# A change to a kernel

A Trainium2 kernel in raw Bass. Each change is traced through the code before it is run; then its result is given, and at the end why.

## The inputs

From the reference program:

~~~python
D_MODEL = 1024
BATCH = 1
SEQ = 512
DEPTH = 2
DEC_BATCH = 8
DEC_SEQ = 1
PAST_LEN = 2048
PAGE_SIZE = 128
N_HEADS = 8
N_KV_HEADS = 2
KV_GROUP = N_HEADS // N_KV_HEADS
ATTN_WIDTH = D_MODEL // 2
HEAD_DIM = ATTN_WIDTH // N_HEADS
ROPE_THETA = 500000.0
N_IDX_HEADS = 8
IDX_DIM = 64
TOPK_MAX = 256
Q_BLOCK = 128
POOL_WINDOWS = (2, 4, 8, 16)
N_POOL_GROUPS = len(POOL_WINDOWS)
POOL_WIDTH = D_MODEL - ATTN_WIDTH
POOL_GROUP_DIM = POOL_WIDTH // N_POOL_GROUPS
POOL_BUF = max(POOL_WINDOWS) - 1
D_FF = 2816
CONV_WIDTH = 3
RMS_EPS = 1e-6
SPLIT_SIZES = (ATTN_WIDTH, N_KV_HEADS * HEAD_DIM, N_KV_HEADS * HEAD_DIM,
               N_IDX_HEADS * IDX_DIM, IDX_DIM, N_IDX_HEADS, POOL_WIDTH)
IN_WIDTH = sum(SPLIT_SIZES)
kernel_name = "hymba_dsa_pool_convffn_step"
_drawn_inputs = setup_inputs
def setup_inputs(seed: int = 0) -> dict:
    key = jax.random.key(seed)
    ks = jax.random.split(key, 24)
    n_pages = PAST_LEN // PAGE_SIZE
    n_phys = (DEC_BATCH * n_pages * 5) // 4
    f32 = jnp.float32
    nrm = lambda k, shape, s=1.0: jax.random.normal(k, shape, f32) * s
    gain = lambda k: 1.0 + 0.05 * jax.random.normal(k, (DEPTH, D_MODEL), f32)
    page_table = jax.random.permutation(ks[7], n_phys)[:DEC_BATCH * n_pages].reshape(DEC_BATCH, n_pages).astype(jnp.int32)
    return {
        'x_prompt': nrm(ks[0], (BATCH, SEQ, D_MODEL)),
        'x_sample': nrm(ks[1], (DEC_BATCH, DEC_SEQ, D_MODEL)),
        'cache_k': nrm(ks[2], (DEPTH, n_phys, PAGE_SIZE, N_KV_HEADS, HEAD_DIM)),
        'cache_v': nrm(ks[3], (DEPTH, n_phys, PAGE_SIZE, N_KV_HEADS, HEAD_DIM)),
        'cache_idx_k': nrm(ks[4], (DEPTH, n_phys, PAGE_SIZE, IDX_DIM)),
        'state_pool': nrm(ks[5], (DEPTH, DEC_BATCH, POOL_BUF, POOL_WIDTH)),
        'state_conv': nrm(ks[6], (DEPTH, DEC_BATCH, CONV_WIDTH - 1, D_FF)),
        'page_table': page_table,
        'g_pre_mix': gain(ks[8]),
        'w_in': nrm(ks[9], (DEPTH, D_MODEL, IN_WIDTH), D_MODEL ** -0.5),
        'w_pool': nrm(ks[10], (DEPTH, N_POOL_GROUPS, POOL_GROUP_DIM, POOL_GROUP_DIM), POOL_GROUP_DIM ** -0.5),
        'pool_scale': 1.0 + 0.1 * nrm(ks[11], (DEPTH, POOL_WIDTH)),
        'w_out': nrm(ks[12], (DEPTH, D_MODEL, D_MODEL), D_MODEL ** -0.5),
        'g_post_mix': gain(ks[13]),
        'g_pre_ffn': gain(ks[14]),
        'w_gate': nrm(ks[15], (DEPTH, D_MODEL, D_FF), D_MODEL ** -0.5),
        'w_val': nrm(ks[16], (DEPTH, D_MODEL, D_FF), D_MODEL ** -0.5),
        'conv_w': nrm(ks[17], (DEPTH, CONV_WIDTH, D_FF), 0.5),
        'conv_b': nrm(ks[18], (DEPTH, D_FF), 0.02),
        'w_down': nrm(ks[19], (DEPTH, D_FF, D_MODEL), D_FF ** -0.5),
        'g_post_ffn': gain(ks[20]),
    }
def setup_inputs(seed=0):
    import zlib
    import numpy as np
    out = dict(_drawn_inputs(seed))
    spreads = {}
    factors = {'conv_b': 2.801}
    for name, (base, spread) in spreads.items():
        noise = np.random.default_rng([zlib.crc32(name.encode()), seed]).standard_normal(out[name].shape)
        drawn = base * np.exp(spread * noise) if base else spread * noise
        out[name] = __import__('jax').numpy.asarray(drawn.astype(out[name].dtype))
    for name, factor in factors.items():
        out[name] = (out[name] * factor).astype(out[name].dtype)
    return out
~~~

## The kernel

This version passes the check below. Parts that the changes do not touch are left out, as marked.

~~~python
from contextlib import ExitStack
import numpy as np
import concourse.bass as bass
from concourse import mybir
F32 = mybir.dt.float32
BF16 = mybir.dt.bfloat16
I32 = mybir.dt.int32
ALU = mybir.AluOpType
ACT = mybir.ActivationFunctionType
AX = mybir.AxisListType
P = 128
D_MODEL, SEQ, DEPTH, NB = 1024, 512, 2, 8
PAST, PAGE = 2048, 128
N_PHYS = 160
N_HEADS, HD = 8, 64
TOPK_P, TOPK_S = 128, 256
WINDOWS = (2, 4, 8, 16)
POOL_BUF = 15
D_FF = 2816
EPS = 1e-6
ROPE_THETA = 500000.0
Q0, K0, V0, QI0, KI0, XP0, IN_WIDTH = 0, 512, 640, 768, 1280, 1352, 1864
KD = D_MODEL // P
NF = D_FF // P
TOK = SEQ + NB
HT = TOK // 2
NT = SEQ // P
NPG = PAST // PAGE
NPP = NPG // 2
KVW = 328
NEG = -3.0e38
TAKEN = -3.3e38
KEYS_BEFORE = {1: 0, 2: 256, 3: 640}
KEYS_ALL = 1152
_CONST = [("ident", P), ("ones", P), ("cosT", TOK), ("sinT", TOK), ("cosN", 40), ("sinN", 40), ("rot", P),
# ... lines 36 to 42 left out
NCONST = _n
def constants():
    c = np.zeros((P, NCONST), np.float32)
    def put(name, a, rows=P):
        lo, hi = CO[name]
        c[:rows, lo:hi] = a
# ... lines 49 to 55 left out
    ct, st, rot = np.ones((P, TOK)), np.zeros((P, TOK)), np.zeros((P, P))
# ... lines 57 to 91 left out
    lo, hi = CO["bits"]
# ... lines 93 to 96 left out
QI_T, XP_T, Q_T, PM_T, WO_T, GV_T = 0, 4, 8, 12, 16, 24
DN_T = GV_T + 2 * NF
TILES = DN_T + KD
EVAC_GATE = 24
EVAC_DN = EVAC_GATE + NF
EVACS = EVAC_DN + KD
C_WO, C_GV = 8, 12
C_DN = C_GV + NF
CHUNKS = C_DN + KD
CHUNK_DMAS = {0: 3, 1: 1, 2: 1, 3: 1, 4: 1, 5: 4, 6: 4, 7: 1, 8: 3, 9: 3, 10: 3, 11: 3}
def dmas_before(c):
    return sum(CHUNK_DMAS.get(i, 2 if i < C_DN else 1) for i in range(c % 2, c + 1, 2))
SLOT_DMAS = (dmas_before(CHUNKS - 2), dmas_before(CHUNKS - 1))
UNITS = NT * N_HEADS
BITS = 31
def build(nc, A, O, scratch):
    ctx = ExitStack()
    class Signal:
        def __init__(self, name, per):
            self.sem, self.per = ctx.enter_context(nc.semaphore(name)), per
        def __call__(self, rnd, n):
            return self.sem, rnd * self.per + n
    class Steps(Signal):
        def begin(self, rnd):
            self.rnd, self.n = rnd, 0
        def add(self, ins):
            ins.then_inc(self.sem, 1)
            self.n += 1
        def last(self):
            return self(self.rnd, self.n)
        def end(self):
            assert self.n == self.per, (self.sem, self.n)
    with ctx:
        def sb(name, shape, dt=F32):
            return ctx.enter_context(nc.sbuf_tensor(name, shape, dt))
        C = sb("C", [P, NCONST])
        def const(name, rows=P):
            lo, hi = CO[name]
            return C[0:rows, lo:hi]
# ... lines 136 to 142 left out
        W = sb("W", [P, 2, NF * P])
        vec_rows = sb("vec_rows", [P, P])
        V = sb("V", [P, P])
# ... lines 146 to 148 left out
        NAT = sb("NAT", [P, 5, KVW])
# ... lines 150 to 152 left out
        WI = sb("WI", [P, 5, 8])
        QQ = sb("QQ", [P, 8 * TOK])
        qiT = QQ[:, 0:4 * TOK].rearrange("p (k t) -> p k t", k=4)
        qT = QQ[:, 4 * TOK:].rearrange("p (k t) -> p k t", k=4)
        conv_rows = QQ[0:16, 0:D_FF]
        QZ = sb("QZ", [P, 2, TOK])
        SQ = sb("SQ", [P, 4, TOK])
        RB = SQ[:, :, 0:SEQ]
        SQ0 = SQ[:, 0, :]
        ix = SQ0[0:16, 0:256].rearrange("p (w b i) -> p w b i", w=2, b=NB)
        ixf = SQ0[0:16, 256:384].rearrange("p (b i) -> p b i", b=NB)
        ixi = SQ0[0:16, 384:512].bitcast(I32).rearrange("p (b i) -> p b i", b=NB)
        sc2 = SQ[:, 1, 0:P]
        pT2 = SQ[:, 1, P:2 * P].rearrange("p (t c) -> p t c", t=2)
        QC = sb("QC", [P, 2, TOK])
        TS = sb("TS", [P, TOK])
        rstd = sb("rstd", [P, TOK])
        SEL = sb("SEL", [P, 3 * KEYS_ALL])
        SCT, WK, NOT = (SEL[:, i * KEYS_ALL:(i + 1) * KEYS_ALL] for i in range(3))
        M8 = sb("M8", [P, 8])
        XPb = sb("XPb", [P, 4, POOL_BUF + SEQ])
        XS = sb("XS", [P, 4, NB])
        G = SEL[:, 0:2 * 522].rearrange("p (a t) -> p a t", a=2)
        CV = SEL[:, 1044:1044 + 2 * TOK].rearrange("p (a t) -> p a t", a=2)
        GE = SEL[:, 2084:2084 + 2 * TOK].rearrange("p (a t) -> p a t", a=2)
        CVO = QQ[32:42, 0:D_FF]
        POUT, POUT2 = QZ[0:15, 0, 0:512], QZ[0:NB, 1, 0:512]
        S, S2, J, J2, SA, PA = (yR[0:64, 6144 + 257 * i:6401 + 257 * i] for i in range(6))
        posI = yR[:, 7686:8070].bitcast(I32).rearrange("p (a c) -> p a c", a=3)
        IK = yR[:, 0:64 * P].rearrange("p (j d) -> p j d", j=64)
        KG = yR[:, 0:16 * P].rearrange("p (j d) -> p j d", j=16)
        VG = yR[:, 2048:4096].rearrange("p (j d) -> p j d", j=16)
        KTS = yR[:, 4096:6144].rearrange("p (j d) -> p j d", j=16)
        DIFF = yR[:, 8192:8192 + 4 * TOK].rearrange("p (g t) -> p g t", g=4)
        OA = yR[:, 8192:9216].bitcast(BF16).rearrange("p (c i) -> p c i", i=16)
        OB = yR[:, 9216:11264].bitcast(BF16).rearrange("p (c w i) -> p c w i", w=2, i=16)
        LA = moR[:, 0:4 * 527].rearrange("p (g t) -> p g t", g=4)
        LB = moR[:, 2108:2108 + 3 * 527].rearrange("p (g t) -> p g t", g=3)
        KIS = moR[:, 0:1024].rearrange("p (a t) -> p a t", a=2)
        SW = moR[:, 1024:2048]
        ARS = moR[:, 0:1024].rearrange("p (a t) -> p a t", a=2)
        ARP = moR[:, 1024:3072].rearrange("p (a t) -> p a t", a=4)
        ART = moR[:, 3072:4096].rearrange("p (a t) -> p a t", a=2)
        att = sb("att", [P, 4, 4])
        PT = sb("PT", [P, NB, NPG], I32)
# ... lines 198 to 210 left out
        IDX = sb("IDX", [P, NB, 2], I32)
# ... lines 212 to 215 left out
        ps = ctx.enter_context(nc.psum_tensor("ps", [P, 8, 512], F32))
        def main(g):
            return ps[:, 2 * (g % 2):2 * (g % 2) + 2, 0:HT]
        def halves(ap):
            return ap.rearrange("p (f t) -> p f t", f=2)
# ... lines 221 to 242 left out
        evac = Signal("evac", EVACS)
# ... lines 244 to 251 left out
        sel_ready = Signal("sel_ready", 3)
# ... lines 253 to 260 left out
        sT_mm = Signal("sT_mm", 2)
        sT_ev = Signal("sT_ev", 1)
# ... lines 263 to 311 left out
        passed = {e.engine: Signal(f"passed{i}", 0) for i, e in
                  enumerate((nc.sync, nc.gpsimd, nc.tensor, nc.scalar, nc.vector))}
        ffn_step = Steps("ffn_step", 4)
        pool_step = Signal("pool_step", 1)
        def gain(a, k):
            return V[:, 8 * a + k:8 * a + k + 1]
        G_PRE_MIX, G_POST_MIX, G_PRE_FFN, G_POST_FFN = range(4)
        def wslot(c):
            return W[:, c % 2, :]
        def pair_w(c):
            return wslot(c)[:, 0:2048].rearrange("p (k n) -> p k n", k=KD)
        x_rows = yR[:, 0:NT * D_MODEL].rearrange("p (t d) -> p t d", t=NT)
        xs_rows = yR[0:NB, 4096:4096 + D_MODEL]
        def wait_alone(eng, sem, value):
            eng.wait_ge(sem, value)
            eng.sem_inc(passed[eng.engine].sem, 1)
        block = ctx.enter_context(nc.Block())
        @block.sync
        def _(sp):
            sp.dma_start(C[:, :], A["consts"]).then_inc(const_in.sem, 16)
            sp.dma_start(PT[:, :, :].rearrange("p b j -> p (b j)"),
                         A["page_table"].rearrange("b j -> (b j)").partition_broadcast(P)).then_inc(const_in.sem, 16)
            sp.dma_start(x_rows, A["x_prompt"][0].rearrange("(t p) d -> p t d", p=P)).then_inc(x_in.sem, 16)
            sp.dma_start(xs_rows, A["x_sample"][:, 0, :]).then_inc(x_in.sem, 16)
            def layer(l):
                w_in = A["w_in"][l].rearrange("(k p) n -> p k n", p=P)
                def load(c):
                    s = w_in_slot[c % 2].sem
                    if c == 0:
                        d = wslot(0)[:, 0:KD * KVW].rearrange("p (k n) -> p k n", k=KD)
                        sp.dma_start(d[:, :, 0:128], w_in[:, :, K0:K0 + 128]).then_inc(s, 16)
                        sp.dma_start(d[:, :, 128:200], w_in[:, :, KI0:KI0 + 72]).then_inc(s, 16)
                        sp.dma_start(d[:, :, 200:328], w_in[:, :, V0:V0 + 128]).then_inc(s, 16)
# ... lines 345 to 418 left out
                def gate_value(i, slot):
                    d = W[:, slot, 0:2048].rearrange("p (a k n) -> p a k n", a=2, k=KD)
                    for a, name in enumerate(("w_gate", "w_val")):
                        sp.dma_start(d[:, a], A[name][l].rearrange("(k p) (i n) -> p k i n", p=P, n=P)[:, :, i, :]
                                     ).then_inc(w_in_slot[slot].sem, 16)
# ... lines 424 to 450 left out
        def _(gp):
# ... lines 452 to 456 left out
            def cos_part(l, j):
                wait_alone(gp, *evac(l, (QI_T if j < 4 else Q_T - 4) + j + 1))
                if j >= 2:
                    wait_alone(gp, *rope_done(l, j - 1))
                nc.gpsimd.tensor_tensor(QC[:, j % 2, :], QZ[:, j % 2, :], const("cosT"), ALU.mult
                                        ).then_inc(qc_ready.sem, 1)
            def add_updates(l, at):
                for k in range(KD):
                    wait_alone(gp, *upd(l, at + k + 1))
                    nc.gpsimd.tensor_tensor(xT[:, k, :], xT[:, k, :], mo[:, k, :], ALU.add
                                            ).then_inc(x_ready.sem, 1)
            def layer(l):
# ... lines 469 to 476 left out
                for j in range(4):
                    cos_part(l, j)
                wait_alone(gp, *evac(l, Q_T))
                wait_alone(gp, *stok_ready(l, 2))
                wait_alone(gp, *sdot_mm(l, 17))
# ... lines 482 to 514 left out
        def _(pe):
# ... lines 516 to 526 left out
            def squares(l, n, k):
                for f in range(2):
                    last = mm(ps[:, 4 + f, 0:HT], ones, SQ[:, k % 4, f * HT:(f + 1) * HT],
                              start=(k == 0), stop=(k == KD - 1))
                last.then_inc(sq_used.sem, 1)
            def arrived(l, c):
                pe.wait_ge(*w_in_slot[c % 2](l, 16 * dmas_before(c)))
            def product(g, lhsT, rhs, nk, extras=None, before=None):
                for k in range(nk):
                    if before:
                        before(k)
                    for f in range(2):
                        last = mm(ps[:, 2 * (g % 2) + f, 0:HT], lhsT(k), rhs[:, k, f * HT:(f + 1) * HT],
                                  start=(k == 0), stop=(k == nk - 1))
                    if extras and k % 2 == 1 and k < nk - 1:
                        extras.pop(0)()
                last.then_inc(tile_done.sem, 1)
                if extras:
                    extras.pop(0)()
            def layer(l):
# ... lines 547 to 561 left out
                for t in range(5):
                    m, bank = (P, t) if t < NT else (NB, 6)
                    pe.wait_ge(*(evac(l, 0) if t < NT else prep_ev(l, 3)))
                    for k in range(KD):
                        if t == 0:
# ... lines 567 to 569 left out
                    last.then_inc(kv_mm.sem, 1)
                def tile8(g, c, u, rhs=hT, **kw):
                    product(g, lambda k: pair_w(c)[:, k, u * P:(u + 1) * P], rhs, KD, **kw)
                def partner(j):
                    pe.wait_ge(*evac(l, (QI_T if j < 4 else Q_T - 4) + j + 1))
                    if j == 0:
                        pe.wait_ge(*kv_ev(l, 5))
                        pe.wait_ge(*kt_ev(l, 4))
                    elif j == 4:
                        pe.wait_ge(*sw_used(l, 8))
                    else:
                        pe.wait_ge(*rot_used(l, j))
                    for f in range(2):
                        last = mm(ps[:, 6 + f, 0:HT], const("rot"), QZ[:, j % 2, f * HT:(f + 1) * HT],
                                  start=True, stop=True)
                    last.then_inc(rot_mm.sem, 1)
                for j in range(4):
                    if j % 2 == 0:
                        arrived(l, 1 + j // 2)
                    pe.wait_ge(*(kv_ev(l, 2 + 2 * j) if j < 2 else evac(l, j - 1)))
                    tile8(QI_T + j, 1 + j // 2, j % 2)
                    if j == 1:
# ... lines 592 to 606 left out
                for d in range(24):
# ... lines 608 to 614 left out
                    mm(ps[:, 4 + d % 2, 0:P * (t + 1)], qiT[rows, h // 2, t * P:(t + 1) * P],
                       kiT[rows, 0:P * (t + 1)], start=True, stop=True).then_inc(dot_mm.sem, 1)
                pe.wait_ge(*rot_used(l, 4))
                mm(ps[:, 6, 0:32], const("swap"), qiT[:, 0:4, SEQ:TOK], start=True, stop=True
                   ).then_inc(qib_mm.sem, 1)
                pe.wait_ge(*wd_ready(l, 1))
                mm(ps[:, 7, 0:64], ones[0:8, :], wdiag[:, :, :].rearrange("p b h -> p (b h)"),
                   start=True, stop=True).then_inc(qib_mm.sem, 1)
                def page_products(g):
                    pe.wait_ge(*pg_ev(l, g + 1))
                    for i in range(4):
                        q = 4 * g + i
                        last = mm(ps[:, 6 + q // 32, 16 * (q % 32):16 * (q % 32) + 16],
                                  KIS[:, g % 2, i * P:(i + 1) * P], qib[:, q // NPP, :], start=True, stop=True)
                    last.then_inc(sdot_mm.sem, 1)
                pe.wait_ge(*pages_in(l, 16 * 64))
                for g in range(16):
                    pe.wait_ge(*(dot_relu(l, 23 + g) if g < 2 else pg_ev(l, g - 1)))
                    for i in range(4):
                        last = turn(ps[:, 4 + g % 2, i * P:(i + 1) * P], IK[:, 4 * g + i, :], ident)
                    last.then_inc(pg_mm.sem, 1)
                    if g == 1:
                        pe.wait_ge(*qib_ev(l, 5))
                    if g >= 1:
                        page_products(g - 1)
                page_products(15)
                mm(ps[0:NB, 4, 0:64], kiT[0:64, SEQ:TOK], qib[0:64, :, 0:8], start=True, stop=True
                   ).then_inc(sdot_mm.sem, 1)
                for j in range(4):
                    if j % 2 == 0:
                        arrived(l, 3 + j // 2)
                    pe.wait_ge(*evac(l, XP_T + j - 1))
                    tile8(XP_T + j, 3 + j // 2, j % 2)
                def scores_turned():
                    wait_alone(pe, *stok_ready(l, 2))
                    for e in range(2):
                        last = turn(ps[0:64, 4, e * P:(e + 1) * P], sTok[:, e:P:2], ident)
                    last.then_inc(sT_mm.sem, 1)
                    mm(ps[0:64, 5, 0:1], const("newrow", 8), snew[:, :], start=True, stop=True
                       ).then_inc(sT_mm.sem, 1)
                def count(s):
                    def go():
                        wait_alone(pe, *cnt_ready(l, s + 1))
                        mm(ps[0:64, 4 + s % 2, 300:301], const("same", 64), (cntB if s % 2 else cntA),
                           start=True, stop=True).then_inc(cnt_mm.sem, 1)
                    return go
                extras = [scores_turned] + [count(s) for s in range(1 + BITS)]
                for j in range(4):
                    if j % 2 == 0:
                        arrived(l, 5 + j // 2)
                    pe.wait_ge(*evac(l, Q_T + j - 1))
                    tile8(Q_T + j, 5 + j // 2, j % 2, extras=extras)
                    if j >= 1:
                        partner(3 + j)
                partner(7)
                pe.wait_ge(*rot_used(l, 8))
                for g in range(4):
                    turn(ps[0:15, 6, g * P:(g + 1) * P], XPb[:, g, 512:527], ident)
                for g in range(4):
                    last = turn(ps[0:NB, 7, g * P:(g + 1) * P], XS[:, g, :], ident)
                last.then_inc(pout_mm.sem, 1)
                arrived(l, 7)
                wp = wslot(7)[:, 0:512].rearrange("p (g d) -> p g d", g=4)
                for g in range(4):
                    pe.wait_ge(*evac(l, PM_T + g - 1))
                    pe.wait_ge(*diff_ready(l, 2 * g + 2))
                    for f in range(2):
                        last = mm(ps[:, 2 * (g % 2) + f, 0:HT], wp[:, g, :], DIFF[:, g, f * HT:(f + 1) * HT],
                                  start=True, stop=True)
                    last.then_inc(tile_done.sem, 1)
                    for _ in range(3):
                        if extras:
                            extras.pop(0)()
                while extras:
                    extras.pop(0)()
                def pick_a():
                    wait_alone(pe, *pick_ready(l, 2))
                    wait_alone(pe, *evac(l, WO_T))
                    mm(ps[0:64, 3, 0:1], const("same", 64), cntA, start=True, stop=True).then_inc(pick_mm.sem, 1)
                    mm(ps[0:64, 3, 1:2], const("below", 64), cntB, start=True, stop=True).then_inc(pick_mm.sem, 1)
                def pick_b():
                    wait_alone(pe, *pick_ready(l, 3))
                    mm(ps[0:64, 3, 2:3], const("below", 64), cntA, start=True, stop=True).then_inc(pick_mm.sem, 1)
                    mm(ps[0:64, 3, 3:4], const("newto", 64), J[:, 256:257], start=True, stop=True
                       ).then_inc(pick_mm.sem, 1)
                def pick_c():
                    wait_alone(pe, *pick_ready(l, 4))
                    for g in range(2):
                        last = turn(ps[:, 3, P + 64 * g:P + 64 * g + 64], S2[:, g * P:(g + 1) * P],
                                    ident[0:64, 0:64])
                    last.then_inc(pos_mm.sem, 1)
                def pick_d():
                    wait_alone(pe, *hot_ready(l, 1))
                    for b in range(NB):
                        for g in range(2):
                            for pp in range(NPP):
                                c = 64 * g + NPP * b + pp
                                last = mm(ps[0:16, 3, 256 + 32 * b:288 + 32 * b], OA[:, c, :],
                                          OB[:, c, :, :].rearrange("p w i -> p (w i)"),
                                          start=(g == 0 and pp == 0), stop=(g == 1 and pp == NPP - 1))
                    last.then_inc(list_mm.sem, 1)
                picks = {1: pick_a, 3: pick_b, 5: pick_c, 9: pick_d}
                def scores(i):
                    t, h = divmod(i, N_HEADS)
                    rows = slice(64 * (h // 4), 64 * (h // 4) + 64)
                    if i == 0:
                        pe.wait_ge(*rope_done(l, 8))
                        pe.wait_ge(*evac(l, WO_T))
                    if i >= 3:
                        pe.wait_ge(*qk_used(l, i - 2))
                    mm(ps[:, i % 3, 0:P * (t + 1)], qT[rows, h % 4, t * P:(t + 1) * P],
                       kT[rows, 0:P * (t + 1)], start=True, stop=True).then_inc(qk_mm.sem, 1)
                def turn_probs(i):
                    t = i // N_HEADS
                    pe.wait_ge(*prob_ready(l, i + 1))
                    if i >= 2:
                        pe.wait_ge(*pt_ev(l, i - 1))
                    for kt in range(t + 1):
                        last = turn(ps[:, 4 + i % 2, kt * P:(kt + 1) * P], ARP[:, i % 4, kt * P:(kt + 1) * P], ident)
                    last.then_inc(pt_mm.sem, 1)
# ... lines 735 to 773 left out
                mm(ps[0:64, 3, 400:408], qb[:, :, :].rearrange("p b h -> p (b h)"), kT[:, SEQ:TOK],
                   start=True, stop=True).then_inc(qs_mm.sem, 1)
                wait_alone(pe, *sp_ready(l, 2))
                for t in range(2):
# ... lines 778 to 792 left out
                for m in range(KD):
                    if m % 2 == 0:
                        arrived(l, C_WO + m // 2)
                    if m >= 2:
                        pe.wait_ge(*evac(l, WO_T + m - 1))
                        squares(l, 1, m - 2)
                    tile8(WO_T + m, C_WO + m // 2, m % 2)
                for k in (6, 7):
                    pe.wait_ge(*evac(l, WO_T + k + 1))
                    squares(l, 1, k)
                for k in range(KD):
                    pe.wait_ge(*sq_ready(l, KD + k + 1))
                    squares(l, 2, k)
                def gate_value(i, r, u, first):
# ... lines 807 to 809 left out
                    def h_there(k):
                        pe.wait_ge(*h_ready(l, KD + k + 1))
                    pe.wait_ge(*evac(l, i + EVAC_GATE))
                    product(0, lambda k: w[:, 0, k, :], hT, KD, before=h_there if first and u == 0 else None)
                    if first and u == 0:
                        pe.wait_ge(*evac(l, GV_T))
                    else:
                        pe.wait_ge(*val_used(l, i))
                    product(1, lambda k: w[:, 1, k, :], hT, KD)
                    pe.wait_ge(*evac(l, i + EVAC_GATE + 1))
                    if not first:
                        pe.wait_ge(*co_ev(l, i - 1))
# ... lines 822 to 827 left out
                for m in range(KD):
                    arrived(l, C_DN + m)
                    if m < 2:
                        pe.wait_ge(*val_used(l, NF))
                        pe.wait_ge(*evac(l, EVAC_DN))
                    else:
                        pe.wait_ge(*evac(l, EVAC_DN + m - 1))
                        squares(l, 3, m - 2)
                    c = C_DN + m
                    product(DN_T + m, lambda k: wslot(c)[:, k * P:(k + 1) * P], yT, NF)
                for k in (6, 7):
                    pe.wait_ge(*evac(l, EVAC_DN + k + 1))
                    squares(l, 3, k)
            with pe.Fori(0, DEPTH) as l:
# ... lines 842 to 853 left out
        def _(act):
            def copy(out, in_):
                return nc.scalar.activation(out, in_, ACT.Copy)
# ... lines 857 to 861 left out
            def roots(l, n):
                for f in range(2):
                    act.wait_ge(*var_ready(l, 2 * n + f + 1))
                    r = rstd[:, f * HT:(f + 1) * HT]
                    nc.scalar.activation(r, r, ACT.Sqrt).then_inc(root_ready.sem, 1)
            def squares_of_x(l, n):
                for k in range(KD):
                    act.wait_ge(*x_ready(l, 4 * n + k + 1))
                    if k >= 4:
                        act.wait_ge(*sq_used(l, KD * n + k - 3))
                    nc.scalar.activation(SQ[:, k % 4, :], xT[:, k, :], ACT.Square).then_inc(sq_ready.sem, 1)
            def output_tile(l, n, g, k):
                act.wait_ge(*tile_done(l, g + 1))
                if k >= 4:
                    act.wait_ge(*sq_used(l, KD * n + k - 3))
                copy(halves(mo[:, k, :]), main(g))
                nc.scalar.activation(halves(SQ[:, k % 4, :]), main(g), ACT.Square).then_inc(evac.sem, 1)
            def layer(l):
                act.wait_ge(*prep_mm(l, 1))
# ... lines 881 to 891 left out
                def q_copy(j, g):
                    act.wait_ge(*tile_done(l, g + 1))
                    if j >= 2:
                        act.wait_ge(*rot_mm(l, j - 1))
                        act.wait_ge(*qc_ready(l, j - 1))
                    copy(halves(QZ[:, j % 2, :]), main(g)).then_inc(evac.sem, 1)
                q_copy(0, QI_T)
                q_copy(1, QI_T + 1)
# ... lines 900 to 920 left out
                heads = "p b (j two) -> p two j b"
                lo, hi = slice(0, 64), slice(64, 128)
                low = q[lo, :, 0:8].rearrange(heads, two=2)
                high = q[hi, :, 8:16].rearrange(heads, two=2)
                swapped = ps[:, 6, 0:32].rearrange("p (j b) -> p j b", j=4)
                copy(low[:, 0], qiT[lo, :, SEQ:TOK]).then_inc(qib_ev.sem, 1)
                copy(low[:, 1], swapped[lo]).then_inc(qib_ev.sem, 1)
                copy(high[:, 1], qiT[hi, :, SEQ:TOK]).then_inc(qib_ev.sem, 1)
                copy(high[:, 0], swapped[hi]).then_inc(qib_ev.sem, 1)
                act.wait_ge(*qib_mm(l, 2))
                copy(wbc[:, :, :].rearrange("p b h -> p (b h)"), ps[:, 7, 0:64]).then_inc(qib_ev.sem, 1)
                for g in range(16):
                    act.wait_ge(*pg_mm(l, g + 1))
                    if g >= 2:
                        act.wait_ge(*sdot_mm(l, g - 1))
                    copy(KIS[:, g % 2, :], ps[:, 4 + g % 2, :]).then_inc(pg_ev.sem, 1)
                for j in range(4):
                    act.wait_ge(*tile_done(l, XP_T + j + 1))
                    X = ps[:, 2 * (j % 2):2 * (j % 2) + 2, :]
                    copy(XPb[:, j, POOL_BUF:POOL_BUF + HT], X[:, 0, 0:HT])
                    copy(XPb[:, j, POOL_BUF + HT:], X[:, 1, 0:SEQ - HT])
                    copy(XS[:, j, :], X[:, 1, SEQ - HT:HT]).then_inc(evac.sem, 1)
                act.wait_ge(*sT_mm(l, 1))
                copy(S[:, 0:256].rearrange("p (r e) -> p e r", e=2),
                     ps[0:64, 4, 0:256].rearrange("p (e r) -> p e r", e=2)).then_inc(sT_ev.sem, 1)
                for j in range(4):
                    q_copy(4 + j, Q_T + j)
                act.wait_ge(*pout_mm(l, 1))
                act.wait_ge(*qc_ready(l, 8))
                copy(POUT[0:15, :], ps[0:15, 6, :])
                copy(POUT2[:, :], ps[0:NB, 7, :]).then_inc(pout_ev.sem, 1)
                for g in range(4):
                    act.wait_ge(*tile_done(l, PM_T + g + 1))
                    nc.scalar.activation(halves(hT[:, 4 + g, :]), main(g), ACT.Copy, scale=V[:, 32 + g:33 + g]
                                         ).then_inc(evac.sem, 1)
                act.wait_ge(*rope_done(l, 8))
                copy(qb[lo, :, 0:4].rearrange("p b j -> p j b"), qT[lo, :, SEQ:TOK]).then_inc(qib_ev.sem, 1)
                copy(qb[hi, :, 4:8].rearrange("p b j -> p j b"), qT[hi, :, SEQ:TOK]).then_inc(qib_ev.sem, 1)
                def exponentials(i):
                    n = P * (1 + i // N_HEADS)
                    act.wait_ge(*neg_max(l, i + 1))
                    if i >= 4:
                        act.wait_ge(*pt_mm(l, i - 3))
                    a = att[:, i % 4, :]
                    nc.scalar.activation(ARP[:, i % 4, 0:n], ARS[:, i % 2, 0:n], ACT.Exp, bias=a[:, 0:1],
                                         accum_out=a[:, 1:2]).then_inc(exp_done.sem, 1)
                def probs_copied(i):
                    n = P * (1 + i // N_HEADS)
                    act.wait_ge(*pt_mm(l, i + 1))
                    if i >= 2:
                        act.wait_ge(*pv_mm(l, i - 1))
                    copy(ART[:, i % 2, 0:n], ps[:, 4 + i % 2, 0:n]).then_inc(pt_ev.sem, 1)
# ... lines 973 to 1009 left out
                def gate_tile(i, u, first):
                    act.wait_ge(*tile_done(l, i * 2 + GV_T + 1))
                    if not first:
                        act.wait_ge(*conv_done(l, i - 1))
                        act.wait_ge(*co_mm(l, i - 1))
                    copy(halves(G[:, u, 2:522]), main(0)).then_inc(evac.sem, 1)
                    act.wait_ge(*conv_done(l, i + 1))
                    if not first:
# ... lines 1018 to 1040 left out
        def _(dve):
# ... lines 1042 to 1054 left out
            def inverse_root(l, n):
                dve.wait_ge(*sq_used(l, KD * (n + 1)))
                for f in range(2):
                    ts(rstd[:, f * HT:(f + 1) * HT], ps[:, 4 + f, 0:HT], 1.0 / D_MODEL, EPS, ALU.mult, ALU.add
                       ).then_inc(var_ready.sem, 1)
                for f in range(2):
                    r = rstd[:, f * HT:(f + 1) * HT]
                    dve.wait_ge(*root_ready(l, 2 * n + f + 1))
                    nc.vector.reciprocal(r, r).then_inc(rstd_ready.sem, 1)
                dve.wait_ge(*rstd_ready(l, 2 * n + 2))
            def normed(l, n, a):
                inverse_root(l, n)
                for k in range(KD):
                    stt(hT[:, k, :], xT[:, k, :], gain(a, k), rstd[:, :], ALU.mult, ALU.mult).then_inc(h_ready.sem, 1)
            def update(l, n, a):
                inverse_root(l, n)
                for k in range(KD):
                    stt(mo[:, k, :], mo[:, k, :], gain(a, k), rstd[:, :], ALU.mult, ALU.mult).then_inc(upd.sem, 1)
            def layer(l):
                st = dve_step
                st.begin(l)
                def then_wait(ins):
                    st.add(ins)
                    wait_alone(dve, *st.last())
                dve.wait_ge(*prep_ev(l, 3))
                normed(l, 0, G_PRE_MIX)
# ... lines 1081 to 1088 left out
                st.add(tt(r4[2], x2, c, ALU.mult))
                then_wait(tt(r4[3], x1, s, ALU.mult))
                tt(x1, r4[0], r4[1], ALU.subtract)
                tt(x2, r4[2], r4[3], ALU.add).then_inc(nat_ready.sem, 1)
                ts(WI[:, :, :], NAT[:, :, 192:200], 8 ** -0.5, None, ALU.mult).then_inc(nat_ready.sem, 1)
                dve.wait_ge(*nat_ready(l, 2))
                tt(wdiag[:, :, :], WI[0:8, 4, :].unsqueeze(1).broadcast_to([8, NB, 8]),
                   ident[0:8, 0:8].unsqueeze(2).broadcast_to([8, NB, 8]), ALU.mult).then_inc(wd_ready.sem, 1)
                def rope(j):
                    dst = qiT[:, j, :] if j < 4 else qT[:, j - 4, :]
                    dve.wait_ge(*rot_mm(l, j + 1))
                    if j:
                        dve.wait_ge(*rope_done(l, j))
                    tt(halves(TS[:, :]), ps[:, 6:8, 0:HT], halves(const("sinT")), ALU.mult).then_inc(rot_used.sem, 1)
                    dve.wait_ge(*rot_used(l, j + 1))
                    dve.wait_ge(*qc_ready(l, j + 1))
                    tt(dst, TS[:, :], QC[:, j % 2, :], ALU.add).then_inc(rope_done.sem, 1)
                for j in range(4):
                    rope(j)
                for d in range(24):
                    t, h = 1 + d // 8, d % 8
                    n = P * (t + 1)
                    sc = SCT[:, KEYS_BEFORE[t]:KEYS_BEFORE[t] + n]
                    dve.wait_ge(*dot_relu(l, d + 1))
                    if h:
                        dve.wait_ge(*dot_acc(l, d))
                    stt(sc, RB[:, d % 4, 0:n], WI[:, t, h:h + 1],
                        sc if h else const("mask")[:, 384 - P * t:384 - P * t + n],
                        ALU.mult, ALU.add).then_inc(dot_acc.sem, 1)
                wait_alone(dve, *dot_acc(l, 24))
                def choose(t, r):
                    lo, n = KEYS_BEFORE[t], P * (t + 1)
                    left = (SCT if r == 0 else WK)[:, lo:lo + n]
                    then_wait(nc.vector.max(M8[:, :], left))
                    then_wait(nc.vector.match_replace(WK[:, lo:lo + n], M8[:, :], left, TAKEN))
                    if r == TOPK_P // 8 - 1:
                        tt(NOT[:, lo:lo + n], WK[:, lo:lo + n], SCT[:, lo:lo + n], ALU.is_ge
                           ).then_inc(sel_ready.sem, 1)
                for t in (1, 2):
                    for r in range(TOPK_P // 8):
                        choose(t, r)
                dve.wait_ge(*sdot_mm(l, 17))
                dve.wait_ge(*qib_ev(l, 5))
                for b in range(NB):
                    stt(SW[:, P * b:P * b + P].rearrange("p (j h) -> p j h", h=8),
                        ps[:, 6 + b // 4, P * (b % 4):P * (b % 4) + P].rearrange("p (j h) -> p j h", h=8), 0.0,
                        wbc[:, b:b + 1, :].broadcast_to([P, 16, 8]), ALU.max, ALU.mult).then_inc(sw_used.sem, 1)
                stt(sdot[:, :], ps[0:8, 4, 0:64], 0.0, wdiag[:, :, :].rearrange("p b h -> p (b h)"),
                    ALU.max, ALU.mult).then_inc(sw_used.sem, 1)
                dve.wait_ge(*sw_used(l, 9))
                nc.vector.tensor_reduce(sTok[:, :], SW.rearrange("p (c h) -> p c h", h=8), AX.X, ALU.add
                                        ).then_inc(stok_ready.sem, 1)
                nc.vector.tensor_reduce(snew[:, :], sdot[:, :], AX.X, ALU.add).then_inc(stok_ready.sem, 1)
                cand = candI[:, 0:1].bitcast(F32)
                thr = cols[:, 7:8]
                def count(s):
                    src, by = (S, 0.0) if s == 0 else (S2, cand)
                    ts(J[:, :], src[:, :], by, None, ALU.is_ge, ALU.add, accum_out=(cntB if s % 2 else cntA)
                       ).then_inc(cnt_ready.sem, 1)
                def counted(s):
                    return ps[0:64, 4 + s % 2, 300:301]
                def bits_start():
                    dve.wait_ge(*sT_ev(l, 1))
                    dve.wait_ge(*sT_mm(l, 2))
                    then_wait(tt(S[:, 256:257], ps[0:64, 5, 0:1], const("newneg", 64), ALU.add))
                    count(0)
                def bits_sign():
                    dve.wait_ge(*cnt_mm(l, 1))
                    then_wait(ts(cols[:, 8:9], counted(0), float(TOPK_S), -2.0, ALU.is_lt, ALU.mult))
                    st.add(ts(sgn, cols[:, 8:9], 1.0, None, ALU.add))
                    then_wait(ts(kth, cols[:, 8:9], -(PAST + 1 - 2 * TOPK_S + 1) / 2.0, float(TOPK_S),
                                 ALU.mult, ALU.add))
                    st.add(ts(S2[:, 0:256], S[:, 0:256], sgn, None, ALU.mult))
                    st.add(stt(S2[:, 256:257], ps[0:64, 5, 0:1], sgn, const("newneg", 64), ALU.mult, ALU.add))
                    then_wait(nc.vector.tensor_copy(candI[:, 0:1], const("bits", 64).bitcast(I32)[:, 30:31]))
                    count(1)
                def bit(s):
                    b = BITS - s
                    bits = const("bits", 64).bitcast(I32)
                    dve.wait_ge(*cnt_mm(l, s + 1))
                    then_wait(ts(candI[:, 1:2], counted(s), kth, float(1 << b), ALU.is_lt, ALU.mult))
                    if b:
                        then_wait(stt(candI[:, 0:1], candI[:, 1:2], bits[:, b - 1:b], candI[:, 0:1],
                                      ALU.bitwise_or, ALU.bitwise_xor))
                        count(s + 1)
                    else:
                        then_wait(tt(candI[:, 0:1], candI[:, 1:2], candI[:, 0:1], ALU.bitwise_xor))
                        then_wait(tt(thr, cand, sgn, ALU.mult))
                steps = [bits_start, bits_sign] + [lambda s=s: bit(s) for s in range(1, BITS + 1)]
                def pooled(g):
                    w = WINDOWS[g]
                    res = (LA[:, 0], LB[:, 0], LA[:, 2], LB[:, 2])[g]
                    edge = const("edge")[:, POOL_BUF * g:POOL_BUF * (g + 1)]
                    if g == 0:
                        dve.wait_ge(*sums_ready(l, 4))
                        dve.wait_ge(*evac(l, Q_T))
                    then_wait(tt(res[:, 15:30], res[:, 15:30], edge, ALU.mult))
                    stt(DIFF[:, g, 0:SEQ], res[:, 15:527], 1.0 / w, XPb[:, g, 15:527], ALU.mult, ALU.subtract
                        ).then_inc(diff_ready.sem, 1)
                    stt(DIFF[:, g, SEQ:TOK], XS[:, g, :], 1.0 / w - 1.0, prevs[:, 8 * g:8 * g + 8],
                        ALU.mult, ALU.add).then_inc(diff_ready.sem, 1)
                for r in range(TOPK_P // 8):
                    choose(3, r)
                    for _ in range(2):
                        if steps:
                            steps.pop(0)()
                    for j in {4: (4,), 6: (5,), 7: (6, 7)}.get(r, ()):
                        rope(j)
                    if r == 7:
                        for g in range(4):
                            pooled(g)
                while steps:
                    steps.pop(0)()
                def pick_a():
                    ts(J[:, :], S[:, :], thr, None, ALU.is_gt, ALU.add, accum_out=cntA).then_inc(pick_ready.sem, 1)
                    ts(J2[:, :], S[:, :], thr, None, ALU.is_equal, ALU.add, accum_out=cntB
                       ).then_inc(pick_ready.sem, 1)
                def pick_b():
                    dve.wait_ge(*pick_mm(l, 2))
                    dve.wait_ge(*pick_ready(l, 2))
                    st.add(ts(need, ps[0:64, 3, 0:1], -1.0, float(TOPK_S), ALU.mult, ALU.add))
                    then_wait(nc.vector.tensor_copy(offs, ps[0:64, 3, 1:2]))
                    then_wait(nc.vector.tensor_tensor_scan(S2[:, :], J2[:, :], J2[:, :], offs, ALU.add, ALU.bypass))
                    then_wait(stt(S2[:, :], S2[:, :], need, J2[:, :], ALU.is_le, ALU.mult))
                    then_wait(tt(J[:, :], J[:, :], S2[:, :], ALU.add))
                    ts(J2[:, 0:256], J[:, 0:256], 1.0, None, ALU.mult, ALU.add, accum_out=cntA
                       ).then_inc(pick_ready.sem, 1)
                def pick_c():
                    dve.wait_ge(*pick_mm(l, 4))
                    st.add(nc.vector.tensor_copy(snegc, ps[0:64, 3, 3:4]))
                    then_wait(nc.vector.tensor_copy(offs, ps[0:64, 3, 2:3]))
                    then_wait(nc.vector.tensor_tensor_scan(S2[:, 0:256], J[:, 0:256], J[:, 0:256], offs,
                                                           ALU.add, ALU.bypass))
                    tt(S2[:, 0:256], S2[:, 0:256], J[:, 0:256], ALU.mult).then_inc(pick_ready.sem, 1)
                def pick_d():
                    dve.wait_ge(*pos_mm(l, 1))
                    then_wait(ts(posI[:, 0, :], ps[:, 3, P:2 * P], -1.0, None, ALU.add))
                    st.add(ts(posI[:, 1, :], posI[:, 0, :], 4, None, ALU.arith_shift_right))
                    then_wait(ts(posI[:, 2, :], posI[:, 0, :], 15, None, ALU.bitwise_and))
                    iota = const("iota16").unsqueeze(1).broadcast_to([P, P, 16])
                    def wide(ap):
                        return ap.unsqueeze(2).broadcast_to([P, P, 16])
                    st.add(tt(OA[:, :, :], wide(posI[:, 1, :]), iota, ALU.is_equal))
                    then_wait(tt(OB[:, :, 1, :], wide(posI[:, 2, :]), iota, ALU.is_equal))
                    then_wait(tt(OB[:, :, 0, :], OB[:, :, 1, :], wide(phys[:, :, :, :].rearrange("p g b j -> p (g b j)")),
                                 ALU.mult))
                    ts(OB[:, :, 1, :], OB[:, :, 1, :], const("tok"), None, ALU.mult).then_inc(hot_ready.sem, 1)
                def pick_e():
                    dve.wait_ge(*list_ev(l, 1))
                    then_wait(stt(ixf[:, :, :], ix[:, 0], float(PAGE), ix[:, 1], ALU.mult, ALU.add))
                    ts(ixi[:, :, :], ixf[:, :, :], base[0:16, :], None, ALU.add).then_inc(list_ready.sem, 1)
                picks = {0: pick_a, 2: pick_b, 4: pick_c, 6: pick_d, 14: pick_e}
                def masked(i):
# ... lines 1242 to 1255 left out
                def normalised(i):
                    n = P * (1 + i // N_HEADS)
                    dve.wait_ge(*exp_done(l, i + 1))
                    then_wait(nc.vector.reciprocal(att[:, i % 4, 2:3], att[:, i % 4, 1:2]))
                    ts(ARP[:, i % 4, 0:n], ARP[:, i % 4, 0:n], att[:, i % 4, 2:3], None, ALU.mult
                       ).then_inc(prob_ready.sem, 1)
                dve.wait_ge(*sel_ready(l, 3))
                for i in range(UNITS + 1):
                    if i < UNITS:
# ... lines 1265 to 1270 left out
                dve.wait_ge(*qs_ev(l, 2))
                then_wait(tt(tmp8[:, :], ps[0:64, 3, 400:408], const("diag", 64), ALU.mult))
                then_wait(nc.vector.tensor_reduce(SA[:, 256:257], tmp8[:, :], AX.X, ALU.add))
                then_wait(ts(cols[:, 9:10], snegc, -NEG, NEG, ALU.mult, ALU.add))
                st.add(tt(SA[:, 256:257], SA[:, 256:257], cols[:, 9:10], ALU.add))
                then_wait(stt(SA[:, 255:256], snegc, NEG, SA[:, 255:256], ALU.mult, ALU.add))
                nc.vector.tensor_reduce(sm[:, 0:1], SA[:, :], AX.X, ALU.max, negate=True).then_inc(ss_ready.sem, 1)
                dve.wait_ge(*se_ready(l, 1))
                then_wait(nc.vector.reciprocal(sm[:, 2:3], sm[:, 1:2]))
                ts(PA[:, :], PA[:, :], sm[:, 2:3], None, ALU.mult).then_inc(sp_ready.sem, 1)
                dve.wait_ge(*sp_ready(l, 1))
                ts(pnd[:, :], const("diag", 64), PA[:, 256:257], None, ALU.mult).then_inc(sp_ready.sem, 1)
                st.add(ts(base[:, :], base[:, :], float(N_PHYS * PAGE), None, ALU.add))
                update(l, 1, G_POST_MIX)
# ... lines 1285 to 1289 left out
                def conv_tile(i, u, rnd, first):
# ... lines 1291 to 1297 left out
                    g, cv = G[:, u, :], CV[:, u, :]
                    dve.wait_ge(*evac(l, i + (EVAC_GATE + 1)))
                    if not first:
                        dve.wait_ge(*gelu_done(l, i - 1))
# ... lines 1302 to 1322 left out
_SHAPES = {
# ... lines 1324 to 1331 left out
def kernel(**inputs):
# ... lines 1333 to 1337 left out
    A = {n[3:]: nc.dram_tensor(n, a.shape, mybir.dt.from_np(a.dtype), kind="ExternalInput").ap()
         for n, a in arrays.items()}
    O = {n: nc.dram_tensor(f"out_{n}", s, F32, kind="ExternalOutput").ap() for n, s in _SHAPES.items()}
    scratch = nc.dram_tensor("slot_lists", (NB, TOPK_S), I32, kind="Internal").ap()
# ... lines 1342 to 1345 left out
~~~

## The check

Each version is built for the chip and then run in the instruction-level simulator with its race detector on. The run must end, and the outputs must be finite and agree with the reference within bounds. A version can fail by a data race, a semaphore race, a deadlock, NaN or inf, wrong values, a read of memory that it has not written, or a refusal by the build. The simulator fills memory that was never written with NaN and refuses most reads of bytes that still belong to an earlier tile. The race detector takes semaphore waits and drains, with what follows from them, as order. Queue order serves between TensorE's matmuls and transposes, except in the row-tile case below; on another engine it does not order a compute instruction's write after an earlier compute instruction's read, whatever the distance. It also counts as data races, when nothing orders them, two engines on one PSUM bank and 32-partition quadrant, reads included; two matmuls from different row tiles of one tiling mode into one bank and quadrant; and two Pool instructions in which different Q7 cores both read or both write the same 16 partitions, the cores being counted from each operand's start partition. A wait on an engine's compute instruction covers its earlier compute instructions. Most reads of SBUF or PSUM bytes last written under another tensor's name are refused, padding included.

## Change 1, to the kernel above

~~~diff
--- before.py
+++ after.py
@@ -169,7 +169,7 @@
         rstd = sb("rstd", [P, TOK])
         SEL = sb("SEL", [P, 3 * KEYS_ALL])
         SCT, WK, NOT = (SEL[:, i * KEYS_ALL:(i + 1) * KEYS_ALL] for i in range(3))
-        M8 = sb("M8", [P, 8])
+        M8 = sb("M8", [P, 2, 8])
         XPb = sb("XPb", [P, 4, POOL_BUF + SEQ])
         XS = sb("XS", [P, 4, NB])
         G = SEL[:, 0:2 * 522].rearrange("p (a t) -> p a t", a=2)
@@ -326,6 +326,7 @@
             eng.wait_ge(sem, value)
             eng.sem_inc(passed[eng.engine].sem, 1)
         block = ctx.enter_context(nc.Block())
+        nc.disable_value_cache = True
         @block.sync
         def _(sp):
             sp.dma_start(C[:, :], A["consts"]).then_inc(const_in.sem, 16)
@@ -640,11 +641,6 @@
                 page_products(15)
                 mm(ps[0:NB, 4, 0:64], kiT[0:64, SEQ:TOK], qib[0:64, :, 0:8], start=True, stop=True
                    ).then_inc(sdot_mm.sem, 1)
-                for j in range(4):
-                    if j % 2 == 0:
-                        arrived(l, 3 + j // 2)
-                    pe.wait_ge(*evac(l, XP_T + j - 1))
-                    tile8(XP_T + j, 3 + j // 2, j % 2)
                 def scores_turned():
                     wait_alone(pe, *stok_ready(l, 2))
                     for e in range(2):
@@ -661,12 +657,19 @@
                 extras = [scores_turned] + [count(s) for s in range(1 + BITS)]
                 for j in range(4):
                     if j % 2 == 0:
+                        arrived(l, 3 + j // 2)
+                    pe.wait_ge(*evac(l, XP_T + j - 1))
+                    tile8(XP_T + j, 3 + j // 2, j % 2, extras=extras)
+                for j in range(4):
+                    if j % 2 == 0:
                         arrived(l, 5 + j // 2)
                     pe.wait_ge(*evac(l, Q_T + j - 1))
                     tile8(Q_T + j, 5 + j // 2, j % 2, extras=extras)
                     if j >= 1:
                         partner(3 + j)
                 partner(7)
+                for step in extras:
+                    step()
                 pe.wait_ge(*rot_used(l, 8))
                 for g in range(4):
                     turn(ps[0:15, 6, g * P:(g + 1) * P], XPb[:, g, 512:527], ident)
@@ -682,11 +685,6 @@
                         last = mm(ps[:, 2 * (g % 2) + f, 0:HT], wp[:, g, :], DIFF[:, g, f * HT:(f + 1) * HT],
                                   start=True, stop=True)
                     last.then_inc(tile_done.sem, 1)
-                    for _ in range(3):
-                        if extras:
-                            extras.pop(0)()
-                while extras:
-                    extras.pop(0)()
                 def pick_a():
                     wait_alone(pe, *pick_ready(l, 2))
                     wait_alone(pe, *evac(l, WO_T))
@@ -1116,17 +1114,32 @@
                         sc if h else const("mask")[:, 384 - P * t:384 - P * t + n],
                         ALU.mult, ALU.add).then_inc(dot_acc.sem, 1)
                 wait_alone(dve, *dot_acc(l, 24))
-                def choose(t, r):
+                def best(t, r):
                     lo, n = KEYS_BEFORE[t], P * (t + 1)
                     left = (SCT if r == 0 else WK)[:, lo:lo + n]
-                    then_wait(nc.vector.max(M8[:, :], left))
-                    then_wait(nc.vector.match_replace(WK[:, lo:lo + n], M8[:, :], left, TAKEN))
-                    if r == TOPK_P // 8 - 1:
-                        tt(NOT[:, lo:lo + n], WK[:, lo:lo + n], SCT[:, lo:lo + n], ALU.is_ge
-                           ).then_inc(sel_ready.sem, 1)
-                for t in (1, 2):
-                    for r in range(TOPK_P // 8):
-                        choose(t, r)
+                    st.add(nc.vector.max(M8[:, t % 2, :], left))
+                    return st.last()
+                def taken(t, r):
+                    lo, n = KEYS_BEFORE[t], P * (t + 1)
+                    left = (SCT if r == 0 else WK)[:, lo:lo + n]
+                    st.add(nc.vector.match_replace(WK[:, lo:lo + n], M8[:, t % 2, :], left, TAKEN))
+                    return st.last()
+                def chosen(t):
+                    lo, n = KEYS_BEFORE[t], P * (t + 1)
+                    tt(NOT[:, lo:lo + n], WK[:, lo:lo + n], SCT[:, lo:lo + n], ALU.is_ge
+                       ).then_inc(sel_ready.sem, 1)
+                found, left = [None, None], [None, None]
+                for r in range(TOPK_P // 8):
+                    for i, t in enumerate((1, 2)):
+                        if left[i]:
+                            wait_alone(dve, *left[i])
+                        found[i] = best(t, r)
+                    for i, t in enumerate((1, 2)):
+                        wait_alone(dve, *found[i])
+                        left[i] = taken(t, r)
+                for i, t in enumerate((1, 2)):
+                    wait_alone(dve, *left[i])
+                    chosen(t)
                 dve.wait_ge(*sdot_mm(l, 17))
                 dve.wait_ge(*qib_ev(l, 5))
                 for b in range(NB):
@@ -1188,15 +1201,19 @@
                     stt(DIFF[:, g, SEQ:TOK], XS[:, g, :], 1.0 / w - 1.0, prevs[:, 8 * g:8 * g + 8],
                         ALU.mult, ALU.add).then_inc(diff_ready.sem, 1)
                 for r in range(TOPK_P // 8):
-                    choose(3, r)
-                    for _ in range(2):
-                        if steps:
-                            steps.pop(0)()
-                    for j in {4: (4,), 6: (5,), 7: (6, 7)}.get(r, ()):
+                    if r:
+                        wait_alone(dve, *left)
+                    found = best(3, r)
+                    steps.pop(0)()
+                    wait_alone(dve, *found)
+                    left = taken(3, r)
+                    steps.pop(0)()
+                    for j in {11: (4,), 13: (5,), 15: (6, 7)}.get(r, ()):
                         rope(j)
-                    if r == 7:
-                        for g in range(4):
-                            pooled(g)
+                    if 11 <= r < 15:
+                        pooled(r - 11)
+                wait_alone(dve, *left)
+                chosen(3)
                 while steps:
                     steps.pop(0)()
                 def pick_a():
~~~

### Trace

1. The hunks in the diff's order:
 - `M8` grows from [P, 8] to [P, 2, 8], which is 32 bytes more per partition.
 - `nc.disable_value_cache = True` is set after the Block opens.
 - PE: the XP loop (tiles 4 to 7, banks 0 to 3) leaves its place before `scores_turned`.
 - PE: the XP loop returns after `extras` is built, now with `extras=extras`. A `for step in extras` drain follows `partner(7)`.
 - PE: the extras pops in and after the PM loop are removed.
 - DVE: `choose` splits into `best`, `taken` and `chosen`; t=1 and t=2 interleave over M8 slots 1 and 0 and over SCT, WK, NOT.
 - DVE: the t=3 loop places steps around the waits; `rope(4..7)` move to r=11, 13 and 15, and `pooled(0..3)` to r=11..14.
 - No hunk touches ACT or Pool.

2. M8. Can slots collide? `M8[:, t % 2, :]` gives slot 1 for t=1, slot 0 for t=2 and slot 1 for t=3. At r=0 `best(1,0)` and `best(2,0)` write different slots. `wait_alone(dve, *found[i])` precedes each `taken`, so the max output has landed. At r=1 `wait_alone(dve, *left[i])` precedes the next `best`, which covers both the WK read and the rewrite of the slot. At r=15 the same holds, and `chosen(t)` follows a wait on `left[i]`. For t=3 slot 1 is rewritten after `left[0]` was waited for. WK ranges are [0:256], [256:640] and [640:1152], which are disjoint. The Trainium skill warns that a same-engine read after write on the Vector engine needs a semaphore; each such pair here has one.

3. Step counts. Old `choose` added 2 for each of 48 calls, 96 in all. New `best` plus `taken` adds 2 over 32 calls and 2 over 16, 96 again. `steps` holds 2 + 31 = 33 entries; 16 trips pop 32, and the `while` takes the last. The `Steps` total is unchanged, so `end()` sees the same number.

4. The flag `disable_value_cache` is an attribute assignment; the printed lines do not show what reads it. No verdict can rest on it.

5. PE extras count. `product` with nk=8 pops at k=1, 3 and 5 and once after the last matmul, 4 per tile. Eight tiles pop 32 of the 33 entries (`scores_turned`, then `count(0)`..`count(30)`). The final `for step in extras` runs `count(31)`. The PM loop's pops are not needed for the count.

6. Do the later ropes cycle with the counts? By the end of Q tile j=1, 24 entries are popped: up to `count(22)`. DVE at r=11 runs steps 22 and 23; step 23 is `bit(22)`, which waits for `cnt_mm(l, 23)`, already issued on PE. Then `rope(4)` waits for `rot_mm(l, 5)` from `partner(4)`, which comes right after tile 1. At r=13 step 27 is `bit(26)`, met by `count(26)` in tile 2, and `partner(5)` follows tile 2 after `rot_used(l, 5)` from `rope(4)`. At r=15 step 31 is `bit(30)`, met by `count(30)` in tile 3; `rope(6)` and `rope(7)` meet `partner(6)` and `partner(7)`. This tail is consistent in itself, as far as these four parties go.

7. Now the head of the new order, first layer, l=0, XP tile j=0. PE waits `arrived(l, 3)` and `evac(l, 3)`, then issues the k=0 and k=1 matmuls. At k=1 it pops `scores_turned`: `wait_alone(pe, *stok_ready(l, 2))`. Does DVE get there? DVE waits for `sdot_mm(l, 17)`, which PE raised before this tile, and `qib_ev(l, 5)`, then writes sTok and snew and raises stok_ready to 2. It then enters the t=3 loop. So this wait is satisfied. PE issues the turns into bank 4 and the newrow product into bank 5, and sT_mm reaches 2.

8. At k=3 PE pops `count(0)`: `wait_alone(pe, *cnt_ready(l, 1))`. Who raises cnt_ready to 1? Only the DVE `count(0)` inside `bits_start`, whose first line is `dve.wait_ge(*sT_ev(l, 1))`. DVE reaches it at r=0, after `best(3, 0)`.

9. Who raises sT_ev? ACT's copy of `S[:, 0:256]`, ending `.then_inc(sT_ev.sem, 1)`. Its place in the ACT stream is after
 `for j in range(4): act.wait_ge(*tile_done(l, XP_T + j + 1))`.
 The first of these, j=0, asks for tile_done 5 in layer 0. Four increments come from the QI tiles (numbers 0 to 3). The fifth is `last.then_inc(tile_done.sem, 1)` of XP tile 0, issued after the k=7 matmuls.

10. Can that fifth increment come while PE stands at k=3? `product` issues k=4..7 only after `extras.pop(0)()` returns, and the wait inside it sits in PE's own instruction stream ahead of those matmuls. The Trainium skill's PE reordering covers pulling LDWEIGHTS ahead; MATMULs stay in program order, so the tile-ending matmul cannot pass the blocked wait. `wait_alone` emits the wait followed by a `passed` increment, neither of which releases anything ACT needs.

11. The question whether another path raises sT_ev or cnt_ready: sT_ev has per 1 and the one printed increment; cnt_ready is raised only in the DVE `count`. In layer 0 both hold 0. In the old order the XP tiles had no extras, so ACT could finish all four evacuations and the S copy before `count(0)` was needed inside Q tile 0. The diff leaves ACT's order as it was, so the cycle is PE `count(0)` → DVE `bits_start` → ACT S copy → ACT XP evacuation 0 → PE XP tile 0.

12. Remaining places, briefly. `scores_turned` writes banks 4 and 5: the last ACT reads there were covered by `pg_ev(l, 16)` in `page_products(15)`, and the DVE read of sdot in bank 4 by stok_ready 2. XP tiles write banks 0 to 3, away from these. `pooled(0)` at r=11 still has its own waits on `sums_ready(l, 4)` and `evac(l, Q_T)`. These come after the blocked point.

13. Weighing: operands are legal, the Vector interleave is ordered, and the counts agree. The one fault found is the four-link cycle of steps 8 to 11, met in the first layer on any schedule, since each wait is on a value that only a blocked instruction can supply. No race is seen ahead of it on the printed lines. The forecast is that the run stops with PE, DVE and ACT waiting on each other.

Verdict before the run: it deadlocks (chance of passing: 3 in 100).

### Result

The version deadlocked.

~~~text
DeadlockException: Deadlock detected!
simulate(): machine quiescent with 8 timeline(s) still parked — deadlock:
  Core 0: PE waits for DVE, DVE waits for ACT, ACT waits for PE.
  The program has branches, so an instruction said to be still to come may never run.
  Core 0: PE is stuck at I-2115 (EventSemaphore, just before kernel.py:654): cnt_ready (Sem143) is 0 and must be >= 1. DVE I-7735 (TensorScalarPtr, kernel.py:1159) would add 1, but comes 4 instructions after I-11335, where DVE is stuck; 31 more instructions would add to it.
  Core 0: DVE is stuck at I-11335 (FusedRegOps, just before kernel.py:1166): sT_ev (Sem142) is 0 and must be >= 1. ACT I-5513 (Activation, kernel.py:854) would add 1, but comes 16 instructions after I-5481, where ACT is stuck.
  Core 0: ACT is stuck at I-5481 (Activation, kernel.py:854): tile_done (Sem122) is 4 and must be >= 5. PE I-1490 (Matmult, kernel.py:540) adds 1 on each pass of its loop, and PE is stuck in that loop at I-2115; 39 more instructions would add to it.
  Core 0: SP is stuck at I-222 (EventSemaphore, just before kernel.py:354): tile_done (Sem122) is 4 and must be >= 6. PE I-1490 (Matmult, kernel.py:540) adds 1 on each pass of its loop, and PE is stuck in that loop at I-2115; 39 more instructions would add to it.
  Core 0: PL is stuck at I-891 (EventSemaphore, just after kernel.py:462): evac (Sem123) is 4 and must be >= 8. ACT I-4986 (Activation, kernel.py:854) adds 1 on e
~~~

## Trying a fix

Steps 8 to 11 found it: PE at cnt_ready 0 of 1, DVE at sT_ev 0 of 1, ACT at tile_done 4 of 5. The S copy has to precede ACT's XP evacuations; moving only this copy keeps the new PE interleave. The message is cut at PL.

~~~diff
--- before.py
+++ after.py
@@ -933,4 +933,7 @@
                         act.wait_ge(*sdot_mm(l, g - 1))
                     copy(KIS[:, g % 2, :], ps[:, 4 + g % 2, :]).then_inc(pg_ev.sem, 1)
+                act.wait_ge(*sT_mm(l, 1))
+                copy(S[:, 0:256].rearrange("p (r e) -> p e r", e=2),
+                     ps[0:64, 4, 0:256].rearrange("p (e r) -> p e r", e=2)).then_inc(sT_ev.sem, 1)
                 for j in range(4):
                     act.wait_ge(*tile_done(l, XP_T + j + 1))
@@ -939,7 +942,4 @@
                     copy(XPb[:, j, POOL_BUF + HT:], X[:, 1, 0:SEQ - HT])
                     copy(XS[:, j, :], X[:, 1, SEQ - HT:HT]).then_inc(evac.sem, 1)
-                act.wait_ge(*sT_mm(l, 1))
-                copy(S[:, 0:256].rearrange("p (r e) -> p e r", e=2),
-                     ps[0:64, 4, 0:256].rearrange("p (e r) -> p e r", e=2)).then_inc(sT_ev.sem, 1)
                 for j in range(4):
                     q_copy(4 + j, Q_T + j)
~~~

PE raises sT_mm inside XP tile 0 before count(0), so ACT can copy S and raise sT_ev without a finished tile. S overlaps IK, whose last page turns pg_mm 16 covers. Increment totals stay equal. The new risk is a hidden second cycle: pooled(0) at r=11 waits for sums_ready 4, and Pool's left-out order likely places the sums ahead of cos_part(4). That leaves a pass likely. Chance of passing: 84 in 100.

The patched version passed the check.

The run confirms the cycle's cure; the patched version was not run on a chip. The move adds no order between the S copy and the XP evacuations beyond what the change already needs: XP tile 0's last matmul follows `count(0)`, which needs the S copy. The forecast's order for Pool was a guess at left-out lines, and the pass shows only that `pooled(0)` at r=11 is not blocked. No printed place repeats the slip. No run tested the other hunks alone.

## Why change 1 failed

The deciding rule, from the code: one engine's wait blocks its later instructions, so a cycle of waits through three in-order streams never opens. Before the change, no wait inside an XP tile depended on ACT work queued behind that tile's evacuation. A chip would hang too: the Trainium skill gives each engine its own instruction stream, keeps matmuls in program order, and names an unsatisfiable set of waits as a hang cause.

The trace in hindsight. The forecast was right. Steps 8 to 11 decided it and hold. Recounted: 33 extras against 4 pops in each of 8 tiles leave one for the drain; the 96 step increments stay; 33 steps leave one for the `while`; at r=11 the second step is `bit(22)`, needing 23 counts. Step 4's doubt over `nc.disable_value_cache` is settled for the check: the patched version keeps the line and passes. The same pass agrees with steps 2, 3, 6 and 12 in the simulator.

To carry over. When work containing semaphore waits is moved earlier in an engine's stream, follow each wait to its producer, through what each engine on the way must do first in its own program order, and check that none of it needs an instruction that the first engine issues only after the wait. Here that instruction was the last matmul of the tile that ACT had to evacuate first.
